# A change to a kernel

A Trainium2 kernel in raw Bass. Each change is traced through the code before it is run; then its result is given, and at the end why.

## The inputs

From the reference program:

~~~python
D_MODEL = 1024
BATCH = 1
SEQ = 4096
DEPTH = 1
HEAD_DIM = 64
ROT_DIM = HEAD_DIM // 4
ROPE_THETA = 500000.0
BLOCK = 128
N_MEM = 256
D_MIX = D_MODEL
C_HEADS = 4
C_W = C_HEADS * HEAD_DIM
A_Q_HEADS = (D_MIX - C_W) // (2 * HEAD_DIM)
A_KV_HEADS = 2
A_GROUP = A_Q_HEADS // A_KV_HEADS
A_W = A_Q_HEADS * HEAD_DIM
A_KV_W = A_KV_HEADS * HEAD_DIM
A_WINDOW = 128
B_HEADS = A_Q_HEADS
B_W = B_HEADS * HEAD_DIM
B_CONFIGS = ((128, 1), (512, 4), (2048, 16))
RMS_EPS = 1e-6
IN_WIDTHS = (A_W, A_KV_W, A_KV_W, A_W,
             B_W, B_W, B_W, B_W,
             C_W, C_W)
D_IN = sum(IN_WIDTHS)
IN_SPLITS = tuple(int(s) for s in np.cumsum(IN_WIDTHS)[:-1])
kernel_name = "hybrid_swa_sink_dilated_memxattn_layer"
_drawn_inputs = setup_inputs
def setup_inputs(seed: int = 0) -> dict:
    key = jax.random.key(seed)
    ks = jax.random.split(key, 10)
    f32 = jnp.float32
    x = jax.random.normal(ks[0], (BATCH, SEQ, D_MODEL), f32)
    mem = jax.random.normal(ks[1], (BATCH, N_MEM, D_MODEL), f32)
    pre_norm = 1.0 + 0.02 * jax.random.normal(ks[2], (DEPTH, D_MODEL), f32)
    w_in = jax.random.normal(ks[3], (DEPTH, D_MODEL, D_IN), f32) * D_MODEL ** -0.5
    sink_a = 0.5 * jax.random.normal(ks[4], (DEPTH, A_Q_HEADS), f32)
    mem_norm = 1.0 + 0.02 * jax.random.normal(ks[5], (DEPTH, D_MODEL), f32)
    w_mem_kv = jax.random.normal(ks[6], (DEPTH, D_MODEL, 2 * C_W), f32) * D_MODEL ** -0.5
    w_out = jax.random.normal(ks[7], (DEPTH, D_MIX, D_MODEL), f32) * D_MIX ** -0.5
    post_norm = 1.0 + 0.02 * jax.random.normal(ks[8], (DEPTH, D_MODEL), f32)
    return {"x": x, "mem": mem, "pre_norm": pre_norm, "w_in": w_in,
            "sink_a": sink_a, "mem_norm": mem_norm, "w_mem_kv": w_mem_kv,
            "w_out": w_out, "post_norm": post_norm}
def setup_inputs(seed=0):
    import zlib
    import numpy as np
    out = dict(_drawn_inputs(seed))
    spreads = {}
    factors = {'sink_a': 8.0, 'mem_norm': 5.989, 'post_norm': 4.222}
    for name, (base, spread) in spreads.items():
        noise = np.random.default_rng([zlib.crc32(name.encode()), seed]).standard_normal(out[name].shape)
        drawn = base * np.exp(spread * noise) if base else spread * noise
        out[name] = __import__('jax').numpy.asarray(drawn.astype(out[name].dtype))
    for name, factor in factors.items():
        out[name] = (out[name] * factor).astype(out[name].dtype)
    return out
~~~

## The kernel

This version passes the check below. Parts that the changes do not touch are left out, as marked.

~~~python
import itertools
from collections import namedtuple
from contextlib import ExitStack
import concourse.bass as bass
from concourse import mybir
F32 = mybir.dt.float32
F32R = mybir.dt.float32r
ALU = mybir.AluOpType
ACT = mybir.ActivationFunctionType
P = 128
D = 1024
KD = D // P
SEQ = 4096
NMEM = 256
HD = 64
CHUNK = 512
HALF = SEQ // 2
NCH = HALF // CHUNK
# ... lines 19 to 25 left out
MEM_TILES = (20, 21)
QK_ROWS = 1536
# ... lines 28 to 34 stand in the diff
    with ExitStack() as ctx:
        sb = lambda n, s, d=F32: ctx.enter_context(nc.sbuf_tensor("p_" + n, s, d))
        sem = lambda n: ctx.enter_context(nc.semaphore("p_" + n))
# ... lines 38 to 40 left out
        KH = KD // 2
        NJ = 7
        NP = len(PAIRS)
# ... lines 44 to 72 left out
        ps_t = ctx.enter_context(nc.psum_tensor("p_ps_t", [P, 2, CHUNK], F32))
# ... lines 74 to 79 left out
        mem = m_all[:, 0:2 * D].rearrange("p (t d) -> p t d", d=D)
# ... lines 81 to 105 left out
        def number(g, j):
            return NJ * g + (FIRST.index(j) if g == 0 else j)
# ... lines 108 to 188 left out
        def slots(body, first=0):
# ... lines 190 to 870 left out
    by = q[:, 0, :].rearrange("p (r a) -> p r a", a=P)
# ... lines 872 to 875 left out
def natural_queries(nc, q, place, copied):
    by = q[:, 0, :].rearrange("p (r a) -> p r a", a=P)
    nc.gpsimd.tensor_copy(q[:, place, :].rearrange("p (b r a) -> p b r a", r=16, a=8),
                          by.rearrange("p r (b a) -> p b r a", a=8)).then_inc(copied, 1)
def by_residue(k):
    return k.rearrange("p (r a) -> p r a", r=16)
def named(**things):
    return namedtuple("Named", list(things))(**things)
class Unit:
    def __init__(self, kind, q, k, keys, tiles, out, column):
        self.kind = kind
        self.q, self.k, self.keys = q, k, keys
        self.tiles, self.out, self.column = tiles, out, column
def units_of(kind, s):
    def far(r):
        return Unit("r16", r, r, 256 if s else 128, [("v16", 0, r), ("v16", 1, r)][0 if s else 0:2 if s else 1], r % 4, r)
# ... lines 892 to 898 stand in the diff
        n = 16 * s + b
        tiles = [("v1", m // 16, m % 16) for m in (n - 1, n) if m >= 0]
        return Unit("r1", b, n, P * len(tiles), tiles, b % 4, (32 if kind == "B" else 0) + b)
# ... lines 902 to 913 left out
    place, at = {"r16": lambda: (0, u.q), "r4": lambda: (1, 4 * u.q[1] + u.q[0]),
                 "r1": lambda: (2 if s is None else 1 + s, u.q), "mem": lambda: (s, u.q)}[u.kind]()
    return q[:, place, at * P:(at + 1) * P]
def keys_of(k, u):
    if u.kind == "mem":
        return k
    by = by_residue(k)
# ... lines 921 to 926 left out
def place_of(bank, u):
    if u.kind in ("r16", "mem"):
        return bank[:, u.out * P:(u.out + 1) * P]
    by = bank.rearrange("p (r a) -> p r a", a=32)
    if u.kind == "r4":
        return by[:, 4 * u.out:4 * u.out + 4, :].rearrange("p i (b a) -> p b i a", a=8)
# ... lines 933 to 940 stand in the diff
    PLANS = [units_of(kind, s) for s in range(2)]
    FLAT = [[u for g in plan for u in g] for plan in PLANS]
    NU = len(FLAT[0])
    NP = NU // 2
    NG = len(PLANS[0])
# ... lines 946 to 952 stand in the diff
    bank_of = []
    at = 0
# ... lines 955 to 960 left out
    def ge(eng, sem, value):
        if not isinstance(value, int) or value > 0:
            eng.wait_ge(sem, value)
    sem = lambda n: ctx.enter_context(nc.semaphore(kind + "_" + n))
    q, k_hi, k_lo, v, pT, ident = buf.q, buf.k_hi, buf.k_lo, buf.v, buf.pT, buf.ident
# ... lines 966 to 985 stand in the diff
    gate_loaded = [sem(f"y_free_gate_loaded{b}") for b in range(2)]
    y_stored = [sem("y_stored0"), buf.last_stored if kind == "C" else sem("y_stored1")]
    mask_loaded = sem("mask_loaded") if prev else None
    scores_ready, max_ready, sums_ready = sem("scores_ready"), sem("max_ready"), sem("sums_ready")
    weighted, turned, turned_copied = sem("weighted"), sem("turned"), sem("turned_copied")
# ... lines 991 to 1002 stand in the diff
    def number(phase):
        return phase[0] * 2 + phase[1]
    def copied_by(p):
        return COPIES * p + (1 if kind == "B" else 0)
    TOTAL = 2 * heads * NP
    def loads(sp):
# ... lines 1009 to 1038 left out
        def load_k(h, s, parts=("hi", "lo")):
# ... lines 1040 to 1080 left out
        def load_gate(h, s):
            if h > 0:
                sp.wait_ge(y_stored[s], 32 * h)
            elif prev:
                sp.wait_ge(prev.y_stored[s], 32 * prev.heads)
            for g in range(2):
                sp.dma_start(gate[g * HD:(g + 1) * HD, s, :], stored_half(sc["gate"], h, s, g)).then_inc(gate_loaded[s], 16)
        def load_mask():
            sp.wait_ge(prev.max_ready, prev.TOTAL - prev.NP + 8)
            sp.dma_start(buf.masks["B16"], io["maskA"]).then_inc(mask_loaded, 16)
        def store(h, s):
            sp.wait_ge(done_sem, (h * 2 + s) * NC + NC)
# ... lines 1093 to 1109 stand in the diff
    def natural_part(p, g):
        return (q[:, 1 + p % 2, g * CHUNK:(g + 1) * CHUNK].rearrange("p (b r a) -> p b r a", r=16, a=8),
                by_residue(q[:, 0, :])[:, :, 32 * g:32 * g + 32].rearrange("p r (b a) -> p b r a", a=8).bitcast(F32))
    def tensor_parts(pe):
        def scores(phase, slot):
            h, s = phase
            n = number(phase) * NP + slot
            if slot == 0:
                p = number(phase)
                if kind == "C":
                    pe.wait_ge(q_loaded[s], 32 * h + 32)
# ... lines 1121 to 1142 left out
            if prev and isinstance(h, int) and h + s == 0 and slot < NS:
                if slot < prev.NS:
                    pe.wait_ge(prev.max_ready, prev.TOTAL - prev.NS + 1 + slot)
                if slot == 3 and prev.kind == "B":
                    pe.wait_ge(prev.coef_ready, prev.phases)
# ... lines 1148 to 1151 left out
            for j in range(2):
                u = FLAT[s][2 * slot + j]
                out = ps_s[:, slot % NS, j, 2 * P - u.keys:]
                w = queries_of(q, u, {"B": None, "A": s, "C": number(phase) % 3}[kind])
# ... lines 1156 to 1178 stand in the diff
            if e == 0:
                if kind == "C":
                    pe.wait_ge(v_loaded[0], 16 * heads)
                elif kind == "A":
# ... lines 1183 to 1189 left out
            first = 2 * e in first_of
# ... lines 1191 to 1198 left out
            for at in range(2):
                for j in range(2):
# ... lines 1201 to 1205 left out
                    tile += 2 * h if kind == "C" else 0
                    last = nc.tensor.matmul(place_of(ps_o[j * HD:(j + 1) * HD, bank % 2, :], u),
# ... lines 1208 to 1211 left out
        def turn(phase, e):
# ... lines 1213 to 1215 left out
            if prev and isinstance(p, int) and p == 0 and e < 2:
                pe.wait_ge(prev.turned_copied, prev.TOTAL + e - 1)
            ge(pe, turned_copied, p * NP + e - 1)
            for j in range(2):
                u = FLAT[s][2 * e + j]
                for at in range(2 - len(u.tiles), 2):
# ... lines 1222 to 1228 stand in the diff
            dve.wait_ge(coef_ready, 1)
        C1 = 1 if kind == "A" else 0
        def scores(phase, slot):
# ... lines 1232 to 1234 left out
            dve.wait_ge(scores_ready, n + 1)
            if prev and isinstance(h, int) and h == 0:
                dve.wait_ge(prev.turned, prev.TOTAL - (1 - s) * prev.NP - NP + slot + 1)
# ... lines 1238 to 1241 left out
            for j in range(2):
                u = FLAT[s][2 * slot + j]
                a = 2 * P - u.keys
                start = sink[:, 1, h:h + 1] if kind == "A" else 3e38
# ... lines 1246 to 1252 stand in the diff
            if (slot, place) == (1, 0):
# ... lines 1254 to 1347 stand in the diff
        def finish_rest(phase, d):
            if kind == "B" and last_of.get(d, -1) >= MERGED:
                c = last_of[d] - MERGED
                add_far(c, 1).then_inc(bank_read, 1)
        def add_far(c, g):
            bank = ps_o[:, (MERGED + c) % 2, :].rearrange("p (u r a) -> p u r a", u=4, a=32)
            far = y16.rearrange("p (u r) a -> p u r a", u=2)
            whole = summed.rearrange("p u (r a) -> p u r a", a=32)
            rows = slice(g * HD, (g + 1) * HD)
            for of in range(2):
                last = nc.vector.tensor_tensor(
# ... lines 1359 to 1361 left out
        def finish_bank(phase, d, c):
# ... lines 1363 to 1368 left out
            if kind == "C":
                by = gate[:, s, c * CHUNK:(c + 1) * CHUNK]
            else:
                by = gate[:, s, :].rearrange("p (r a) -> p r a", a=HD)[:, :, 32 * c:32 * c + 32]
                bank = bank.rearrange("p (u r a) -> p u r a", u=4, a=32)
                by = by.rearrange("p (u r) a -> p u r a", u=4)
# ... lines 1375 to 1378 left out
            else:
                nc.vector.tensor_tensor(by, bank, by, ALU.mult).then_inc(bank_read, 1)
        def gated(phase, d):
            if kind != "B" or last_of.get(d, -1) < MERGED:
                return
            h, s = phase
            c = last_of[d] - MERGED
# ... lines 1386 to 1392 stand in the diff
            p = number(phase)
            act.wait_ge(max_ready, p * NP + slot + 1)
            for j in range(2):
# ... lines 1396 to 1412 stand in the diff
            p = number(phase)
            act.wait_ge(turned, p * NP + e + 1)
            if prev and isinstance(p, int) and p == 0 and e < 4:
                act.wait_ge(prev.values_done, prev.TOTAL + e - 3)
            ge(act, values_done, p * NP + e - 3)
            a = [2 * P - FLAT[s][2 * e + j].keys for j in range(2)]
            if a[0] == a[1]:
                nc.scalar.activation(pT[:, e % 4, :, a[0]:], ps_t[:, e % 2, :, a[0]:],
                                     ACT.Copy).then_inc(turned_copied, 1)
            else:
                nc.scalar.activation(pT[:, e % 4, 0, a[0]:], ps_t[:, e % 2, 0, a[0]:], ACT.Copy)
                nc.scalar.activation(pT[:, e % 4, 1, a[1]:], ps_t[:, e % 2, 1, a[1]:],
                                     ACT.Copy).then_inc(turned_copied, 1)
        def keep(phase, d):
            if not 0 <= last_of.get(d, -1) < MERGED:
                return
            p, g = number(phase), last_of[d]
            act.wait_ge(values_done, p * NP + d + 1)
# ... lines 1431 to 1458 stand in the diff
        sp.dma_start(ahead.yT[:, b, k:k + 4, :], sc["y"][k * P:(k + 4) * P, bass.ts(i, n)].rearrange(
            "(k p) n -> p k n", p=P)).then_inc(ahead.y_loaded[b], 16)
def attend_stage(nc, io, sc, early, probs, ahead):
    with ExitStack() as ctx:
        sb = lambda n, shape, d=F32: ctx.enter_context(nc.sbuf_tensor("a_" + n, shape, d))
        NU = B_UNITS
        sb("early_places", [P, 3 * HALF + 2 * SEQ + FIXED])
        buf = named(
            early=early, last_stored=ahead.last_stored,
            q=early.q,
            k_hi=early.k_hi, k_lo=early.k_lo,
            v={n: sb(n, [P, 2, 16, HD]) for n in ("v16", "v4", "v1")},
# ... lines 1471 to 1481 stand in the diff
        CONSTS = 16 * (3 + len(MASKS))
        groups = []
        for kind in "BAC":
            groups.append(head_group(nc, io, sc, kind, buf, ctx, groups[-1] if groups else None))
        def slots_of(a, c, b, d):
# ... lines 1487 to 1491 left out
            keep = c.g.TAIL if a else 0
# ... lines 1493 to 1505 left out
        def tensor_round(a, c, b, d):
            for i, slot in enumerate(slots_of(a, c, b, d)):
                for v in slot.new:
                    a.parts.scores(a.phase, v)
                if slot.pair:
# ... lines 1511 to 1517 stand in the diff
        def vector_round(a, c, b, d):
            for i, slot in enumerate(slots_of(a, c, b, d)):
                if c:
                    c.parts.exchange(c.phase, i, 0)
                if slot.ahead:
                    x, e = slot.ahead
                    x.parts.scale(x.phase, e)
                if c:
# ... lines 1526 to 1533 stand in the diff
                if slot.four_before:
                    x, e = slot.four_before
                    x.parts.finish_rest(x.phase, e)
                if slot.five_before:
                    x, e = slot.five_before
# ... lines 1539 to 1544 stand in the diff
                    c.parts.exchange(c.phase, i)
                if slot.pair:
                    x, e = slot.pair
                    x.parts.copy(x.phase, e)
                if slot.three_before:
                    x, e = slot.three_before
# ... lines 1551 to 1558 stand in the diff
                parts = parts_of(g)
                for h, s in itertools.product(range(g.heads), range(2)):
                    a = named(g=g, parts=parts, phase=(h, s))
                    round_(a, c, b, d)
                    c, b, d = a, c, b
            round_(None, c, b, d)
        with nc.Block() as block:
            @block.sync
            def _(sp):
                for b in range(4):
                    sp.wait_ge(early.a_stored[b], early.stored[b])
                B, A, C = (g.loads(sp) for g in groups)
# ... lines 1571 to 1664 left out
            def _(pool):
                B, A, C = groups
                half = KD // 2
                def load_sum(n):
                    pool.wait_ge(A.scores_ready, 6 * A.NP)
                    pool.dma_start(ahead.w_sums[n], sc["w_sums"][n * P:(n + 1) * P, :].rearrange(
                        "p (k n) -> p k n", n=CHUNK)).then_inc(ahead.w_sums_moved, 16)
                def load_w(n):
                    pool.wait_ge(B.done_sem, B.phases * NC)
# ... lines 1674 to 1679 stand in the diff
                for n in range(3):
                    pool.wait_ge(C.done_sem, (1 + n) * NC)
                    load_w(n)
                for g in (B, A):
                    for b in range(2):
                        pool.wait_ge(g.y_stored[b], 32 * g.heads)
                pool.wait_ge(C.y_stored[0], 32 * C.heads)
def finish_stage(nc, io, sc, out, ahead):
    with ExitStack() as ctx:
        sb = lambda n, s, d=F32: ctx.enter_context(nc.sbuf_tensor("f_" + n, s, d))
        sem = lambda n: ctx.enter_context(nc.semaphore("f_" + n))
        TW, KH = 256, KD // 2
# ... lines 1692 to 1760 left out
        with nc.Block() as block:
# ... lines 1762 to 1803 left out
                def copy(i, b):
                    act.wait_ge(multiplied, NM * i + 1)
                    if late(i):
                        act.wait_ge(lower_ready, i - 1)
                    nc.scalar.activation(v[:, b, :], ps[:, b, 0, :], ACT.Copy).then_inc(copied, 1)
# ... lines 1809 to 1923 left out
            def _(pe):
                def pair(i, b):
                    for n, j in enumerate(order(i)):
# ... lines 1927 to 1934 left out
                        for k in range(KH):
                            nc.tensor.matmul(bank, y_hi[:, j, k, :], w_hi_at(j, k), start=j < 4 and k == 0, stop=False, skip_group_check=True)
                            nc.tensor.matmul(bank, y_hi[:, j, k, :], w_lo_at(j, k), start=False, stop=False, skip_group_check=True)
                            last = nc.tensor.matmul(bank, y_lo[:, j, k, :], w_hi_at(j, k), start=False, stop=k == KH - 1,
                                                    skip_group_check=True)
                        last.then_inc(multiplied, 1)
# ... lines 1941 to 1945 left out
def build(nc, io, out):
    scratch = lambda n, s, d=F32: nc.dram_tensor("scratch_" + n, s, d, kind="Internal").ap()
    sc = {
        "qk_hi": scratch("qk_hi", [QK_ROWS, SEQ]), "qk_lo": scratch("qk_lo", [QK_ROWS, SEQ]), "w_s": scratch("w_s", [len(PAIRS), 4, P, CHUNK]),
# ... lines 1950 to 1955 stand in the diff
        with ExitStack() as places:
            places.enter_context(nc.sbuf_tensor("probs0", [P, 2 * SEQ], F32))
# ... lines 1958 to 1961 left out
            k_hi, k_lo = (places.enter_context(nc.sbuf_tensor(n, [P, SEQ], F32R)) for n in ("k_hi", "k_lo"))
            fixed = places.enter_context(nc.sbuf_tensor("fixed", [P, FIXED], F32))
            places.enter_context(nc.sbuf_tensor("far_and_middle_values", [P, SEQ], F32))
            w0_hi = places.enter_context(nc.sbuf_tensor("w0_hi", [P, KD // 2, CHUNK], F32R))
        with ExitStack() as places:
            places.enter_context(nc.sbuf_tensor("probs_and_q", [P, 3 * SEQ * 2 + 3 * HALF], F32))
            w_sums = [places.enter_context(nc.sbuf_tensor(f"w_sum{n}", [P, KD // 2, CHUNK], F32)) for n in range(1, 5)]
        at = list(itertools.accumulate([P] + [2 * P] * len(MASKS) + [SEL]))
        consts = named(ident=fixed[:, 0:P], masks={kind: fixed[:, at[i]:at[i + 1]] for i, kind in enumerate(MASKS)},
                       sel=fixed[:, at[3]:at[4]], sink=fixed[:, at[4]:at[4] + 12].rearrange("p (a n) -> p a n", a=2))
        early = named(later_keys=later_keys, consts=consts, consts_loaded=sem("consts_loaded"), q=q, k_hi=k_hi, k_lo=k_lo, q_loaded=sem("q_loaded"), q_copied=sem("q_copied"), k_loaded=[sem(f"k_loaded{s}") for s in range(2)],
                      a_stored=[sem(f"a_stored{b}") for b in range(4)], stored=[])
        sem = lambda n: ctx.enter_context(nc.semaphore("f_" + n))
        differences = named(w_loaded=sem("w_loaded"), w_made=sem("w_made"), w_sums_moved=sem("w_sums_moved"))
        project_stage(nc, io, sc, early, differences)
        probs = ctx.enter_context(nc.sbuf_tensor("probs", [P, 2, B_UNITS, 2 * P], F32))
# ... lines 1978 to 2001 left out
    half, row, a = np.arange(2)[:, None, None], np.arange(16)[None, :, None], np.arange(P)[None, None, :]
# ... lines 2003 to 2005 left out
def constants():
    import numpy as np
    rot = HD // 4
    inv = (np.float32(500000.0) ** (-np.arange(0, rot, 2, dtype=np.float32) / np.float32(rot))).astype(np.float32)
# ... lines 2010 to 2019 left out
    def mask(q, k, inclusive):
        q, k = q[:, None], k[None, :]
# ... lines 2022 to 2029 stand in the diff
            "sel": sel, "ident": np.eye(P, dtype=np.float32)}
def channels(kind, n):
    def group(part, heads):
        first = [h * HD if h < 8 else 1024 + (h - 8) * HD for h in heads]
# ... lines 2034 to 2040 left out
    if kind == "P":
        parts = ((1, 0), (2, 0), (3, 0), (1, 1), (2, 1), (3, 1))[2 * n:2 * n + 2]
        return [group(part, range(8 * i, 8 * i + 8)) for part, i in parts]
    return [tile({"C": MEM_TILES, "V": V_TILES, "G": GATE_TILES}[kind][2 * n + t]) for t in range(2)]
# ... lines 2045 to 2065 left out
~~~

## The check

Each version is built for the chip and then run in the instruction-level simulator with its race detector on. The run must end, and the outputs must be finite and agree with the reference within bounds. A version can fail by a data race, a semaphore race, a deadlock, NaN or inf, wrong values, a read of memory that it has not written, or a refusal by the build. The simulator fills memory that was never written with NaN and refuses most reads of bytes that still belong to an earlier tile.

## Change 1, to the kernel above

~~~diff
--- before.py
+++ after.py
@@ -28,7 +28,7 @@
 QA, KA, QB, KB, QC = 0, 384, 512, 896, 1280
 B_UNITS = 48
 MASKS = ("B16", "B4", "B1")
-SEL = 28 + NCH * P
+SEL = 24
 FIXED = 12 * P
 SWAP = [*range(8, 16), *range(8), *range(24, 32), *range(16, 24)]
 def project_stage(nc, io, sc, early, ahead):
@@ -892,7 +892,7 @@
     def middle(c, r):
         n = NCH * s + c
         tiles = [("v4", m // NCH, (m % NCH) * 4 + r) for m in (n - 1, n) if m >= 0]
-        return Unit("r4", (c, r), (n, r), P * len(tiles), tiles, r, 16 + 4 * c + r)
+        return Unit("r4", (c, r), (n, r), P * len(tiles), tiles, r, 16 + 4 * r + c)
     def near(b):
         if kind == "C":
             return Unit("mem", b, 0, 2 * P, [("v1", 0, 0), ("v1", 0, 1)], b % 4, b)
@@ -933,8 +933,6 @@
     return by[:, :, 8 * u.out:8 * u.out + 8]
 def head_group(nc, io, sc, kind, buf, ctx, prev):
     heads = {"A": 6, "B": 6, "C": 4}[kind]
-    Q_SLOTS = {1: 0, 3: 1, 5: 2, 7: 3}
-    N_SLOTS = {2: 0, 4: 1, 6: 2, 8: 3}
     Q_ORDER = {8: 1, 9: 2, 10: 3, 11: 4}
     q_row = {"A": QA, "B": QB, "C": QC}[kind]
     y_row = {"A": 0, "B": 384, "C": 768}[kind]
@@ -946,7 +944,7 @@
     EARLY = 13 if kind == "B" else 1
     COPIES = {"B": 4, "A": 4, "C": 0}[kind]
     NS = 3 if kind == "B" else 4
-    TAIL = 18 if kind == "B" else 4
+    TAIL = 14 if kind == "B" else 4
     kinds_v = {"A": ["v1"], "B": ["v16", "v4", "v1"], "C": ["v1"]}[kind]
     last_of = {}
     first_of = {}
@@ -966,20 +964,19 @@
     if kind == "C":
         k_hi, k_lo = (buf.v["v4"][:, i, :, :].rearrange("p t n -> p (t n)").bitcast(F32R) for i in range(2))
         v = {"v1": v["v16"]}
-    probs, stat, coef, work = (buf.probs[:, :, B_UNITS - NU:, :], buf.stat[:, :, :, 0:NU], buf.coef[:, :, 0:NU],
+    probs, stat, coef, work = (buf.probs[:, :, B_UNITS - NU:, :], buf.stat, buf.coef[:, :, 0:NU],
                                buf.work[:, :, 0:NU])
     sink, sel, moved = buf.sink, buf.sel, buf.moved
     masks = {"A": {"r1": buf.masks["B16"]}, "C": {"mem": buf.masks["B4"]},
              "B": {"r16": buf.masks["B16"], "r4": buf.masks["B4"], "r1": buf.masks["B1"]}}[kind]
-    gate, picked = buf.gate, buf.picked
+    gate, middles = buf.gate, buf.middles
     y16, summed = buf.probs[:, 0, 0:8, 0:P], buf.probs[:, 0, 8:12, 0:P]
-    sel16, col16, col4 = sel[:, 0:8], sel[:, 8:24], sel[:, 24:28]
-    group4 = sel[:, 28:].rearrange("p (b n) -> p b n", n=P)
+    sel16, col16 = sel[:, 0:8], sel[:, 8:24]
     ps_s, ps_t, ps_o, ps_x = buf.ps_s, buf.ps_t, buf.ps_o, buf.ps_s[:, 3, :, :].rearrange("p a n -> p (a n)")
     q_loaded = [sem(f"q_loaded{s}") for s in range(2)] if kind == "C" else sem("q_loaded")
     q_copied = buf.early.q_copied if kind == "B" else sem("q_copied") if kind == "A" else None
     natural_copied = sem("natural_copied") if kind == "B" else None
-    k_loaded = [[sem(f"k_loaded{i}{s}") for s in range(2)] for i in range(2)]
+    k_loaded = [[sem(f"k_loaded{i}{s}") for s in range({"A": 2, "B": 2 - 2 * i, "C": 1 - i}[kind])] for i in range(2)]
     later_keys = buf.early.later_keys
     v_loaded = [sem(f"v_loaded{s}") for s in range(2)]
     far_v_loaded = [sem(f"far_v_loaded{s}") for s in range(2)] if kind == "B" else None
@@ -991,12 +988,21 @@
     values_done = sem("values_done")
     bank_read = sem("bank_read")
     coef_ready = sem("coef_ready")
-    step, exps_ready = sem("step"), sem("exps_ready")
+    step, exps_ready = (sem("step"), sem("exps_ready")) if kind != "C" else (None, None)
     if kind == "B":
         kept, y_ready, shifted = sem("kept"), sem("y_ready"), sem("shifted")
         spread, gathered, spread_back, gathered_back = sem("spread"), sem("gathered"), sem("spread_back"), sem("gathered_back")
+        weights_ready, middle_stored, middle_loaded, middle_back = (sem(n) for n in (
+            "weights_ready", "middle_stored", "middle_loaded", "middle_back"))
     done_sem = y_ready if kind == "B" else bank_read
-    DVE_STEPS = 8 if kind == "B" else 1
+    DVE_STEPS = 5
+    def stat_of(s, x, u):
+        n = {"r16": lambda: 16 * x + u.q, "r4": lambda: 32 + 8 * u.q[1] + 4 * x + u.q[0],
+             "r1": lambda: (64 if kind == "B" else 0) + 16 * x + u.q, "mem": lambda: 16 * x + u.q}[u.kind]()
+        return stat[:, s, n:n + 1]
+    def near_stat(s, x):
+        first = (64 if kind == "B" else 0) + 16 * x
+        return stat[:, s, first:first + 16]
     def stored_half(of, h, s, g):
         at = s * HALF + g * HALF // 2
         return of[bass.ds(y_row + h * HD, HD), at:at + HALF // 2]
@@ -1093,17 +1099,6 @@
             for g in range(2):
                 sp.dma_start(stored_half(sc["y"], h, s, g), gate[g * HD:(g + 1) * HD, s, :]).then_inc(y_stored[s], 16)
         return named(store=store, q=load_q, k=load_k, v=load_v, gate=load_gate, mask=load_mask, memory=load_memory)
-    def copy_natural(eng, phase, slot, copy):
-        n = number(phase)
-        for p, first in ((0, 1), (1, 10)) if n == 0 else ((n + 1, 2),):
-            if first <= slot < first + 2 and p < 2 * heads:
-                if slot == first:
-                    eng.wait_ge(q_loaded, 32 * p + 32)
-                    if p < 2:
-                        eng.wait_ge(prev.scores_ready, prev.TOTAL)
-                    else:
-                        eng.wait_ge(scores_ready, (p - 1) * NP)
-                copy(p, slot - first)
     def natural_piece(g):
         return (q[:, 2, g * CHUNK:(g + 1) * CHUNK].rearrange("p (b r a) -> p b r a", r=16, a=8),
                 by_residue(q[:, 0, :])[:, :, 32 * g:32 * g + 32].rearrange("p r (b a) -> p b r a", a=8))
@@ -1156,23 +1151,16 @@
                 nc.tensor.matmul(out, w, keys_of(keys_hi, u), start=True, stop=False)
                 last = nc.tensor.matmul(out, w, keys_of(keys_lo, u), start=False, stop=True)
             last.then_inc(scores_ready, 1)
-        def exchange(phase, slot):
-            p, s = number(phase), phase[1]
-            if kind == "B" and slot == 4:
-                pe.wait_ge(spread, p + 1)
+        def gather(phase, slot):
+            if kind == "B" and slot == 11:
+                pe.wait_ge(spread, number(phase) + 1)
                 for x in range(2):
-                    nc.tensor.matmul(ps_x[:, 16 * x:16 * x + 16], moved[:, x, :], col16, start=True, stop=True)
-                for b in range(NCH):
-                    last = nc.tensor.matmul(ps_x[:, 128 + 32 * b:160 + 32 * b].rearrange("p (x n) -> p x n", x=2), group4[:, b, :],
-                                            stat[:, s, :, 16:32], start=True, stop=True)
+                    last = nc.tensor.matmul(ps_x[:, 16 * x:16 * x + 16], moved[:, x, :], col16, start=True, stop=True)
                 last.then_inc(gathered, 1)
-            if kind == "B" and slot == 13:
-                pe.wait_ge(spread_back, p + 1)
-                nc.tensor.matmul(ps_x[:, 64:80], moved[:, 2, :], col16, start=True, stop=True)
-                for r in range(NCH):
-                    last = nc.tensor.matmul(ps_x[:, 256 + 16 * r:272 + 16 * r], group4[:, r, :], work[:, 7, 16:32],
-                                            start=True, stop=True)
-                last.then_inc(gathered_back, 1)
+        def give_back(phase, slot):
+            if kind == "B" and slot == 7:
+                pe.wait_ge(spread_back, number(phase) + 1)
+                nc.tensor.matmul(ps_x[:, 64:80], moved[:, 2, :], col16, start=True, stop=True).then_inc(gathered_back, 1)
         def times_values(phase, e):
             h, s = phase
             p = number(phase)
@@ -1222,7 +1210,7 @@
                     last = nc.tensor.transpose(ps_t[:, e % 2, j, at * P:(at + 1) * P],
                                                probs[:, s, 2 * e + j, at * P:(at + 1) * P], ident[:])
             last.then_inc(turned, 1)
-        return named(scores=scores, exchange=exchange, turn=turn, times_values=times_values)
+        return named(scores=scores, gather=gather, give_back=give_back, turn=turn, times_values=times_values)
     def vector_parts(dve):
         if kind == "A":
             nc.vector.tensor_scalar(sink[:, 1, :], sink[:, 0, :], -1.0, None, ALU.mult).then_inc(coef_ready, 1)
@@ -1246,7 +1234,7 @@
                 last = nc.vector.tensor_tensor_reduce(
                     out=probs[:, s, 2 * slot + j, a:], in0=ps_s[:, slot % NS, j, a:], in1=masks[u.kind][:, a:],
                     scale=-SCALE, scalar=start, op0=ALU.add, op1=ALU.min,
-                    accum_out=stat[:, s, 0, u.column:u.column + 1])
+                    accum_out=stat_of(s, 0, u))
             last.then_inc(max_ready, 1)
         def inverse(phase, slot, place):
             p, s = number(phase), phase[1]
@@ -1254,94 +1242,76 @@
                 dve.wait_ge(sums_ready, p * NP + NP)
                 if kind == "A":
                     dve.wait_ge(exps_ready, p + 1)
-                    nc.vector.tensor_tensor(work[:, 1, :], work[:, 0, :], stat[:, s, 1, :], ALU.add).then_inc(step, 1)
+                    nc.vector.tensor_tensor(work[:, 1, :], work[:, 0, :], near_stat(s, 1), ALU.add).then_inc(step, 1)
                     dve.wait_ge(step, p + 1)
-                nc.vector.reciprocal(coef[:, s, :], work[:, 1, :] if kind == "A" else stat[:, s, 1, :]).then_inc(coef_ready, 1)
+                nc.vector.reciprocal(coef[:, s, :], work[:, 1, :] if kind == "A" else near_stat(s, 1)).then_inc(coef_ready, 1)
         def exchange(phase, slot, place):
             p, s = number(phase), phase[1]
             at = (slot, place)
             done = p * DVE_STEPS
-            m1 = stat[:, s, 0, 32:48]
-            x = ps_x[:, 0:64].rearrange("p (a x n) -> p a x n", a=2, x=2)
+            far = ps_x[:, 0:32].rearrange("p (x b) -> p x b", x=2)
+            middle = middles.rearrange("p (b x c) -> p x c b", x=2, c=NCH)
+            by_chunk = lambda of: of.rearrange("p (c b) -> p c b", b=NCH)
             low, ex, inv = work[:, 1, 0:16], work[:, 3, :], work[:, 6, 0:16]
             if at == (1, 2):
+                dve.wait_ge(gathered, p + 1)
+                nc.vector.tensor_tensor(work[:, 0, 0:16], far[:, 0, :], near_stat(s, 0), ALU.min).then_inc(step, 1)
+            if at == (2, 0):
+                dve.wait_ge(step, done + 1)
+                dve.wait_ge(middle_loaded, 64 * p + 64)
+                nc.vector.tensor_tensor(by_chunk(low), middle[:, 0, :, :], by_chunk(work[:, 0, 0:16]), ALU.min).then_inc(step, 1)
+            if at == (2, 1):
+                dve.wait_ge(step, done + 2)
+                nc.vector.tensor_tensor(work[:, 2, 0:16], low, far[:, 0, :], ALU.subtract)
+                nc.vector.tensor_tensor(by_chunk(work[:, 2, 16:32]), by_chunk(low), middle[:, 0, :, :], ALU.subtract)
+                nc.vector.tensor_tensor(work[:, 2, 32:48], low, near_stat(s, 0), ALU.subtract).then_inc(shifted, 1)
+            if at == (4, 0):
+                dve.wait_ge(exps_ready, p + 1)
                 dve.wait_ge(sums_ready, p * NP + NP)
-                nc.vector.tensor_tensor(moved[:, 0:2, :].rearrange("p x (r a) -> p x r a", a=8),
-                                        stat[:, s, :, 0:16].unsqueeze(3).broadcast_to([P, 2, 16, 8]),
-                                        sel16.unsqueeze(1).unsqueeze(1).broadcast_to([P, 2, 16, 8]), ALU.mult).then_inc(spread, 1)
-            if at == (5, 2):
-                dve.wait_ge(gathered, p + 1)
-                nc.vector.tensor_tensor(picked[:, 0:128].rearrange("p (n r) -> p n r", r=NCH),
-                                        ps_x[:, 128:256].rearrange("p (n r) -> p n r", r=NCH),
-                                        col4.unsqueeze(1).broadcast_to([P, 32, NCH]), ALU.mult).then_inc(step, 1)
-                nc.vector.tensor_tensor(work[:, 0, 0:16], x[:, 0, 0, :], m1, ALU.min).then_inc(step, 1)
-            if at == (6, 0):
-                dve.wait_ge(step, done + 1)
-                nc.vector.reduce_sum(ps_x[:, 32:64].rearrange("p (n b) -> p b n", b=NCH),
-                                     picked[:, 0:128].rearrange("p (b n r) -> p b n r", b=NCH, r=NCH),
-                                     mybir.AxisListType.X).then_inc(step, 1)
-            if at == (6, 1):
+                nc.vector.tensor_tensor(work[:, 4, 0:16], ex[:, 0:16], far[:, 1, :], ALU.mult)
+                nc.vector.tensor_tensor(by_chunk(work[:, 4, 16:32]), by_chunk(ex[:, 16:32]), middle[:, 1, :, :], ALU.mult)
+                nc.vector.tensor_tensor(work[:, 4, 32:48], ex[:, 32:48], near_stat(s, 1), ALU.mult).then_inc(step, 1)
+            if at == (4, 1):
                 dve.wait_ge(step, done + 3)
-                nc.vector.tensor_tensor(low, x[:, 1, 0, :], work[:, 0, 0:16], ALU.min).then_inc(step, 1)
-            if at == (6, 2):
-                dve.wait_ge(step, done + 4)
-                nc.vector.tensor_tensor(work[:, 2, 0:32].rearrange("p (a n) -> p a n", a=2),
-                                        low.unsqueeze(1).broadcast_to([P, 2, 16]), x[:, :, 0, :], ALU.subtract)
-                nc.vector.tensor_tensor(work[:, 2, 32:48], low, m1, ALU.subtract).then_inc(shifted, 1)
-            if at == (9, 0):
-                dve.wait_ge(exps_ready, p + 1)
-                nc.vector.tensor_tensor(work[:, 4, 0:32].rearrange("p (a n) -> p a n", a=2),
-                                        ex[:, 0:32].rearrange("p (a n) -> p a n", a=2), x[:, :, 1, :], ALU.mult)
-                nc.vector.tensor_tensor(work[:, 4, 32:48], ex[:, 32:48], stat[:, s, 1, 32:48], ALU.mult).then_inc(step, 1)
-            if at == (9, 1):
-                dve.wait_ge(step, done + 5)
                 nc.vector.reduce_sum(work[:, 5, 0:16], work[:, 4, :].rearrange("p (a n) -> p n a", a=3),
                                      mybir.AxisListType.X).then_inc(step, 1)
-            if at == (9, 2):
-                dve.wait_ge(step, done + 6)
+            if at == (4, 2):
+                dve.wait_ge(step, done + 4)
                 nc.vector.reciprocal(inv, work[:, 5, 0:16]).then_inc(step, 1)
-            if at == (10, 0):
-                dve.wait_ge(step, done + 7)
+            if at == (5, 0):
+                dve.wait_ge(step, done + 5)
+                nc.vector.tensor_tensor(work[:, 7, 0:16], ex[:, 0:16], inv, ALU.mult)
+                nc.vector.tensor_tensor(work[:, 7, 16:32].rearrange("p (b c) -> p c b", c=NCH), by_chunk(ex[:, 16:32]),
+                                        by_chunk(inv), ALU.mult).then_inc(weights_ready, 1)
                 nc.vector.tensor_tensor(coef[:, s, 32:48], ex[:, 32:48], inv, ALU.mult)
-                nc.vector.tensor_tensor(work[:, 7, 0:32].rearrange("p (a n) -> p a n", a=2),
-                                        ex[:, 0:32].rearrange("p (a n) -> p a n", a=2),
-                                        inv.unsqueeze(1).broadcast_to([P, 2, 16]), ALU.mult).then_inc(shifted, 1)
-            if at == (10, 1):
-                dve.wait_ge(shifted, 2 * p + 2)
+            if at == (5, 1):
+                dve.wait_ge(weights_ready, p + 1)
                 nc.vector.tensor_tensor(moved[:, 2, :].rearrange("p (n a) -> p n a", a=8),
                                         work[:, 7, 0:16].unsqueeze(2).broadcast_to([P, 16, 8]),
                                         sel16.unsqueeze(1).broadcast_to([P, 16, 8]), ALU.mult).then_inc(spread_back, 1)
-            if at == (14, 0):
+            if at == (9, 0):
                 dve.wait_ge(gathered_back, p + 1)
-                nc.vector.tensor_tensor(picked[:, 0:64].rearrange("p (n b) -> p n b", b=NCH),
-                                        ps_x[:, 256:320].rearrange("p (n b) -> p n b", b=NCH),
-                                        col4.unsqueeze(1).broadcast_to([P, 16, NCH]), ALU.mult).then_inc(step, 1)
-                nc.vector.tensor_copy(coef[:, s, 0:16], ps_x[:, 64:80])
-            if at == (14, 1):
-                dve.wait_ge(step, done + 8)
-                nc.vector.reduce_sum(coef[:, s, 16:32].rearrange("p (c r) -> p r c", r=NCH),
-                                     picked[:, 0:64].rearrange("p (r c b) -> p r c b", r=NCH, b=NCH),
-                                     mybir.AxisListType.X).then_inc(coef_ready, 1)
+                nc.vector.tensor_copy(coef[:, s, 0:16], ps_x[:, 64:80]).then_inc(coef_ready, 1)
+        def spread_far(phase, slot):
+            if kind != "B" or slot != 9:
+                return
+            p, s = number(phase), phase[1]
+            dve.wait_ge(sums_ready, p * NP + 8)
+            nc.vector.tensor_tensor(moved[:, 0:2, :].rearrange("p x (r a) -> p x r a", a=8),
+                                    stat[:, s, 0:32].rearrange("p (x r) -> p x r", x=2).unsqueeze(3).broadcast_to([P, 2, 16, 8]),
+                                    sel16.unsqueeze(1).unsqueeze(1).broadcast_to([P, 2, 16, 8]), ALU.mult).then_inc(spread, 1)
         def scale(phase, e):
             h, s = phase
             p = number(phase)
             if e == 0:
                 dve.wait_ge(coef_ready, p + 1 + C1)
+            if kind == "B" and e == 8:
+                dve.wait_ge(middle_back, 64 * p + 64)
             for j in range(2):
                 u = FLAT[s][2 * e + j]
                 place = probs[:, s, 2 * e + j, 2 * P - u.keys:]
                 last = nc.vector.tensor_scalar(place, place, coef[:, s, u.column:u.column + 1], None, ALU.mult)
             last.then_inc(weighted, 1)
-        def copy_queries(phase, slot):
-            p = number(phase)
-            if kind == "B" and slot in N_SLOTS and p > 0:
-                if N_SLOTS[slot] == 0:
-                    dve.wait_ge(q_loaded, 32 * p)
-                    dve.wait_ge(scores_ready, p * NP)
-                nc.vector.tensor_copy(*natural_piece(N_SLOTS[slot])).then_inc(natural_copied, 1)
-            if kind == "A":
-                copy_natural(dve, phase, slot, lambda p, g: nc.vector.tensor_copy(
-                    *natural_part(p, 2 + g)).then_inc(q_copied, 1))
         def finish(phase, d):
             if last_of.get(d, -1) >= MERGED:
                 finish_bank(phase, d, last_of[d] - MERGED)
@@ -1386,7 +1356,7 @@
             dve.wait_ge(bank_read, number(phase) * NC + c + 1)
             by = gate[:, s, :].rearrange("p (u r a) -> p u r a", u=4, a=HD)[:, :, :, 32 * c:32 * c + 32]
             nc.vector.tensor_tensor(by, summed.rearrange("p u (r a) -> p u r a", a=32), by, ALU.mult).then_inc(y_ready, 1)
-        return named(scores=scores, exchange=exchange if kind == "B" else inverse, scale=scale, finish=finish, finish_rest=finish_rest, gated=gated, copy_queries=copy_queries)
+        return named(scores=scores, exchange=exchange if kind == "B" else inverse, spread_far=spread_far, scale=scale, finish=finish, finish_rest=finish_rest, gated=gated)
     def scalar_parts(act):
         def scores(phase, slot):
             h, s = phase
@@ -1396,17 +1366,17 @@
                 u = FLAT[s][2 * slot + j]
                 place = probs[:, s, 2 * slot + j, 2 * P - u.keys:]
                 last = nc.scalar.activation(place, place, ACT.Exp, scale=-1.0,
-                                            bias=stat[:, s, 0, u.column:u.column + 1],
-                                            accum_out=stat[:, s, 1, u.column:u.column + 1])
+                                            bias=stat_of(s, 0, u),
+                                            accum_out=stat_of(s, 1, u))
             last.then_inc(sums_ready, 1)
         def exchange(phase, slot):
             p, s = number(phase), phase[1]
             if kind == "A" and slot == 0:
                 act.wait_ge(max_ready, p * NP + NP)
-                nc.scalar.activation(work[:, 0, :], stat[:, s, 0, :], ACT.Exp,
+                nc.scalar.activation(work[:, 0, :], near_stat(s, 0), ACT.Exp,
                                      bias=sink[:, 0, phase[0]:phase[0] + 1]).then_inc(exps_ready, 1)
-            if kind == "B" and slot == 7:
-                act.wait_ge(shifted, 2 * p + 1)
+            if kind == "B" and slot == 3:
+                act.wait_ge(shifted, p + 1)
                 nc.scalar.activation(work[:, 3, :], work[:, 2, :], ACT.Exp).then_inc(exps_ready, 1)
         def copy(phase, e):
             h, s = phase
@@ -1431,28 +1401,50 @@
             ge(act, bank_read, p * NC)
             nc.scalar.activation(y16[:, 4 * g:4 * g + 4, :], ps_o[:, g % 2, :].rearrange("p (u n) -> p u n", n=P),
                                  ACT.Copy).then_inc(kept, 1)
-        def copy_queries(phase, slot):
-            if kind == "A":
-                copy_natural(act, phase, slot, lambda p, g: nc.scalar.activation(
-                    *natural_part(p, g), ACT.Copy).then_inc(q_copied, 1))
+        return named(scores=scores, exchange=exchange, copy=copy, keep=keep)
+    def pool_parts(pool):
+        def gather(phase):
+            p, s = number(phase), phase[1]
+            pool.wait_ge(sums_ready, p * NP + 20)
+            pool.dma_start(sc["middle_stats"], stat[:, s, 32:64]).then_inc(middle_stored, 16)
+            pool.wait_ge(middle_stored, 32 * p + 16)
+            for b in range(NCH):
+                pool.dma_start(middles[:, 8 * b:8 * b + 8],
+                               sc["middle_stats"][32 * b:32 * b + 32, :].rearrange("j (r e) -> r j e", r=NCH)).then_inc(middle_loaded, 16)
+        def give_back(phase):
+            p, s = number(phase), phase[1]
+            pool.wait_ge(weights_ready, p + 1)
+            pool.dma_start(sc["middle_weights"], work[:, 7, 16:32]).then_inc(middle_stored, 16)
+            pool.wait_ge(middle_stored, 32 * p + 32)
+            for r in range(NCH):
+                pool.dma_start(coef[:, s, 16 + 4 * r:20 + 4 * r],
+                               sc["middle_weights"][32 * r:32 * r + 32, :].rearrange("j (b c) -> b j c", c=NCH)).then_inc(middle_back, 16)
+        def cast(phase):
             p = number(phase)
-            if kind != "B" or slot not in Q_SLOTS or isinstance(p, int) and p == 0:
-                return
-            i = Q_SLOTS[slot]
-            if i == 0:
-                act.wait_ge(scores_ready, p * NP)
-                act.wait_ge(q_loaded, 32 * p)
-            by = by_residue(q[:, 0, :])
-            to = q[:, 1, i * CHUNK:(i + 1) * CHUNK].rearrange("p (b i a) -> p b i a", i=4, a=8)
-            of = by[:, 4 * i:4 * i + 4, :].rearrange("p i (b a) -> p b i a", a=8)
-            nc.scalar.activation(to, of.bitcast(F32), ACT.Copy).then_inc(q_copied, 1)
-        return named(scores=scores, exchange=exchange, copy=copy, keep=keep, copy_queries=copy_queries)
+            if kind == "B" and p > 0:
+                pool.wait_ge(q_loaded, 32 * p)
+                pool.wait_ge(scores_ready, p * NP)
+                for i in range(4):
+                    nc.gpsimd.tensor_copy(q[:, 1, i * CHUNK:(i + 1) * CHUNK].rearrange("p (b i a) -> p b i a", i=4, a=8),
+                                          by_residue(q[:, 0, :])[:, 4 * i:4 * i + 4, :].rearrange(
+                                              "p i (b a) -> p b i a", a=8).bitcast(F32)).then_inc(q_copied, 1)
+                for g in range(4):
+                    nc.gpsimd.tensor_copy(*natural_piece(g)).then_inc(natural_copied, 1)
+            if kind == "A" and p < 2 * heads:
+                pool.wait_ge(q_loaded, 32 * p + 32)
+                if p < 2:
+                    pool.wait_ge(prev.scores_ready, prev.TOTAL)
+                else:
+                    pool.wait_ge(scores_ready, (p - 1) * NP)
+                for g in range(4):
+                    nc.gpsimd.tensor_copy(*natural_part(p, g)).then_inc(q_copied, 1)
+        return named(gather=gather, give_back=give_back, cast=cast)
     return named(
         kind=kind, heads=heads, phases=2 * heads, NP=NP, NS=NS, TAIL=TAIL, EARLY=EARLY, TOTAL=TOTAL,
         scores_ready=scores_ready, values_done=values_done, max_ready=max_ready, turned=turned,
         turned_copied=turned_copied, bank_read=bank_read, coef_ready=coef_ready, done_sem=done_sem, y_stored=y_stored,
         q_copied=q_copied, copied_by=copied_by, natural_copied=natural_copied,
-        loads=loads, tensor_parts=tensor_parts, vector_parts=vector_parts, scalar_parts=scalar_parts)
+        loads=loads, tensor_parts=tensor_parts, vector_parts=vector_parts, scalar_parts=scalar_parts, pool_parts=pool_parts)
 def load_y(sp, sc, ahead, i, b, rows=(0, KD // 2)):
     n = ahead.yT.shape[3]
     for k in rows:
@@ -1471,11 +1463,11 @@
             gate=sb("gate", [P, 2, HALF // 2]),
             probs=probs,
             pT=sb("pT", [P, 4, 2, 2 * P]),
-            stat=sb("stat", [P, 2, 2, NU]),
+            stat=sb("stat", [P, 2, 2 * NU]),
             coef=sb("coef", [P, 2, NU]),
             masks=early.consts.masks, ident=early.consts.ident, sink=early.consts.sink, sel=early.consts.sel,
             work=sb("work", [P, 8, NU]),
-            moved=sb("moved", [P, 3, P]), picked=sb("picked", [P, P]),
+            moved=sb("moved", [P, 3, P]), middles=sb("middles", [P, 32]),
             ps_s=ctx.enter_context(nc.psum_tensor("a_ps_s", [P, 4, 2, 2 * P], F32)),
             ps_t=ctx.enter_context(nc.psum_tensor("a_ps_t", [P, 2, 2, 2 * P], F32)),
             ps_o=ctx.enter_context(nc.psum_tensor("a_ps_o", [P, 2, CHUNK], F32)))
@@ -1511,7 +1503,9 @@
                     x, e = slot.pair
                     x.parts.turn(x.phase, e)
                 if c:
-                    c.parts.exchange(c.phase, i)
+                    c.parts.give_back(c.phase, i)
+                for v in slot.new:
+                    a.parts.gather(a.phase, v)
                 if slot.two_before and slot.two_before[1] % 2:
                     for x, e in (slot.three_before, slot.two_before):
                         x.parts.times_values(x.phase, e)
@@ -1526,8 +1520,6 @@
                     c.parts.exchange(c.phase, i, 1)
                 for v in slot.new:
                     a.parts.scores(a.phase, v)
-                if a:
-                    a.parts.copy_queries(a.phase, i)
                 if slot.three_before:
                     x, e = slot.three_before
                     x.parts.finish(x.phase, e)
@@ -1539,6 +1531,8 @@
                     x.parts.gated(x.phase, e)
                 if c:
                     c.parts.exchange(c.phase, i, 2)
+                for v in slot.new:
+                    a.parts.spread_far(a.phase, v)
         def scalar_round(a, c, b, d):
             for i, slot in enumerate(slots_of(a, c, b, d)):
                 if c:
@@ -1551,8 +1545,18 @@
                     x.parts.keep(x.phase, e)
                 for v in slot.new:
                     a.parts.scores(a.phase, v)
-                if a:
-                    a.parts.copy_queries(a.phase, i)
+        def pool_round(a, c, b, d):
+            if a and a.g.kind == "B":
+                a.parts.cast(a.phase)
+                if c:
+                    c.parts.give_back(c.phase)
+                a.parts.gather(a.phase)
+            elif a and a.g.kind == "A":
+                n = 2 * a.phase[0] + a.phase[1]
+                if n == 0:
+                    a.parts.cast((0, 0))
+                    c.parts.give_back(c.phase)
+                a.parts.cast(((n + 1) // 2, (n + 1) % 2))
         def rounds(eng, round_, parts_of):
             c = b = d = None
             for g in groups:
@@ -1674,6 +1678,7 @@
                     rows, at = ((0, 0), (half, 0), (half, CHUNK))[n]
                     pool.dma_start((ahead.b11, ahead.b21, ahead.b22)[n], io["w_out"][rows * P:(rows + half) * P, at:at + CHUNK].rearrange(
                         "(k p) n -> p k n", p=P)).then_inc(ahead.w_loaded, 16)
+                rounds(pool, pool_round, lambda g: g.pool_parts(pool))
                 for n in range(4):
                     pool.wait_ge(A.done_sem, (9 + n) * NC)
                     load_sum(n)
@@ -1950,6 +1955,7 @@
         **{n: scratch(n, [SEQ, len(V_TILES) * P]) for n in ("v16", "v4", "v1")}, "gate": scratch("gate", [D, SEQ]), "y": scratch("y", [D, SEQ]),
         "mk_hi": scratch("mk_hi", [256, NMEM]), "mk_lo": scratch("mk_lo", [256, NMEM]),
         "mv": scratch("mv", [NMEM, 256]), "w_sums": scratch("w_sums", [4 * P, KD // 2 * CHUNK]),
+        "middle_stats": scratch("middle_stats", [P, 32]), "middle_weights": scratch("middle_weights", [P, 16]),
     }
     with ExitStack() as ctx:
         sem = lambda n: ctx.enter_context(nc.semaphore("e_" + n))
@@ -2022,8 +2028,7 @@
         return np.concatenate([np.where(k >= q if inclusive else k > q, 0.0, NEG), np.where(k <= q, 0.0, NEG)], 1).astype(np.float32)
     j = p[:, None]
     n = lambda m: np.arange(m)[None, :]
-    sel = np.concatenate([j % 8 == n(8), j // 8 == n(16), j // 32 == n(4)]
-                         + [j == 32 * b + n(P) % 32 for b in range(NCH)], 1).astype(np.float32)
+    sel = np.concatenate([j % 8 == n(8), j // 8 == n(16)], 1).astype(np.float32)
     order = token_order()
     return {"cos": cos[:, order], "sin": sin[:, order], "maskB16": mask(at16, at16, True), "maskB4": mask(at4q, at4k, True),
             "maskB1": mask(at1, at1, True), "maskA": mask(at1, at1, False), "maskC": np.zeros((P, 2 * P), np.float32),
~~~

### Trace

**1. The hunks, in order.**
- `SEL` becomes 24 and the constants shrink to match.
- The r4 `column` becomes `16 + 4 * r + c`, and `TAIL` for B goes from 18 to 14.
- `stat` becomes `[P, 2, 96]`, indexed by `stat_of` and `near_stat`. `middles` replaces `picked`.
- `k_loaded` is trimmed, `step`/`exps_ready` are None for C, and four new semaphores serve B. `DVE_STEPS` is 5.
- PE: `gather` (slot 11 of `a`) and `give_back` (slot 7 of `c`) write `ps_x`.
- DVE: `exchange` is rewritten and `spread_far` is added. The DVE and ACT query copies go.
- Pool: `gather` and `give_back` carry the middle statistics through DRAM, and `cast` copies the queries.

**2. Does the middle permutation keep its meaning?** Unit (c, r) has query partition 32·bl + 8·i + a. Near block 4c + bl holds the same token at 32r + 8i + a. `stat_of` puts r4 at 32 + 8r + 4x + c. The load for b takes `"j (r e) -> r j e"`, so `middles[32r+j, 8b+4x+c]` is stat[32b+j, 32+8r+4x+c]. The view `(b x c) -> p x c b` against `by_chunk` (c b) matches near column 4c+b. Going back, work[7] index 16+4b+c at partition 32r+j lands in `coef` column 16+4r+c at partition 32b+j, which is the new `column`. The values agree.

**3. The far path.** `moved` holds stat[p, r] where p%8 == a, and `col16` selects p//8 == b, so the output at (8r+a, b) is stat[8b+a, r]. The return is the mirror image. `far` reads `ps_x[:, 0:32]`, exactly what is written. One PSUM input per DVE instruction, and Pool touches only SBUF and DRAM, as the Trainium skill's PSUM page requires.

**4. Constants, shapes, names.** 128 + 768 + 24 + 12 = 932 columns, inside `FIXED` = 1536. `stat` reaches 64 + 32 = 96, its width. For C, the None semaphores are never used by `inverse`. The DMAs pair [128, 8] with [4, 32, 8] and [128, 4] with [4, 32, 4]: element counts agree. The Trainium skill does not say whether the builder accepts unequal shapes, so this stays a small open risk.

**5. `step` counts.** Increments come at (1,2), (2,0), (4,0), (4,1), (4,2): five per phase. Waits are done+1 to done+5 in that order. For p = 11 they run from 56 to 60. They agree.

**6. DMA semaphores.** `middle_stored`: Pool waits 32p+16 and 32p+32 after each single store, so only one store is in flight. `middle_loaded`: four loads, DVE waits 64p+64. The next four come after `give_back(p)`, which waits `weights_ready`, issued after that DVE wait. `middle_back` is awaited at `e == 8`; the placement of `scale` lies in left-out lines, but the next store waits for the next phase's `weights_ready`. No partial count is mixed, under the full-16 rule of the skill's DMA page.

**7. Pool order.** Round p+1 of B does `cast(p+1)`, `give_back(p)`, `gather(p+1)`. `cast` needs only earlier scores and loaded queries. `gather(p)` precedes `cast(p+1)`, so (2,0) is fed. In A, n=0 casts phase 0, gives back B's phase 11, casts phase 1; n=11 asks for phase 12, which `p < 2 * heads` skips. Four increments per phase still match `COPIES`. No cycle appears.

**8. PSUM bank of `ps_x`.** PE's `give_back` follows `spread_back` at (5,1), after the far reads at (4,0). `gather` of the next phase waits for `spread`, incremented by `spread_far` at `new` slot 9, after the copy at (9,0) if `new` runs with the slot index. `slots_of` is left out, so that last order is not fully visible. A's slot 3 waits for B's `coef_ready`, incremented by the last read of `ps_x`.

**9. Who orders the near minima before (1,2)?** The read is `nc.vector.tensor_tensor(work[:, 0, 0:16], far[:, 0, :], near_stat(s, 0), ALU.min)`. Its sole explicit wait is `dve.wait_ge(gathered, p + 1)`. The columns 64 to 79 are written through `accum_out=stat_of(s, 0, u)` by `scores`, whose completion is `max_ready`. `gathered` comes from PE at slot 11 of the same phase's scoring round, behind `spread`, behind `sums_ready >= p*NP + 8`. It vouches for slots 0 to 7 only. Near units come after the far ones, so their completion is not in that chain.

The removed code had `dve.wait_ge(sums_ready, p * NP + NP)` at (1, 2), ahead of the read of `m1` at (5, 2). That covered all 24 slots, since ACT waits for `max_ready` first. The new code places that wait at (4, 0), after the reads at (1,2) and (2,1).

**10. Could another wait cover it?** In a B-to-B round, if `new` runs with the slot index, slot 1's scores wait on PE. Reuse of three banks would require `max_ready` up to (p+1)*24 - 1, which leaves slot 23 of phase p uncovered.

For p = 11 the following round is A's. The old DVE copied A's queries at slots 1 and 2 after that slot's `scores`, and A's scores need those copies. So in the passing order A's first DVE score could not stand in slots 0 to 2, and `slots_of` is unchanged apart from `TAIL`. Then no score wait intervenes before (1,2). `scale` waits only at e = 0 and e = 8; `finish` waits only at bank ends. With the tail near e = 10 neither seems due, though the exact pairs are in left-out lines.

**11. Is program order on one engine enough?** Completion in order lets a later increment vouch for earlier writes, as with `shifted` on the last of three. But a read needs some wait that has observed it. The skill's VectorE page says the DRAIN does not make a same-engine read-after-write safe, and gives a semaphore as a remedy; it also says one intervening DVE instruction removed the measured staleness, so the values would likely be right. The kernel itself waits on its own `step` even where `scale` and `scores` stand between, as from (2,0) to (2,1). A detector that asks for a semaphore edge finds none for slot 23's `stat` columns.

**12. Other same-engine reads.** `spread_far` waits for `sums_ready` + 8 before reading far stats: covered. (4,0) has the full `sums_ready` wait. (5,1) waits `weights_ready`. `scale` waits `coef_ready`, incremented after `coef[:, s, 32:48]`. Pool's `gather` waits +20; whether the middles end by slot 19 rests on a left-out order.

**13. Weighing.** Layout, counts and Pool ordering close. The standing fault is the unordered read of `near_stat(s, 0)` at (1,2) against `scores`' accumulator writes, since its covering wait moved to (4,0). The forecast is a data race on `stat`. The doubt is whether left-out slot waits cover it, or whether the detector accepts queue order on VectorE.

Verdict before the run: it fails with a data race (chance of passing: 36 in 100).

### Result

The version failed with a data race.

~~~text
RaceCondition: Single-core race (core 0)
READ(a_stat) without proper synchronization with prior op WRITE(a_stat) which is DVE instruction #875, but this READ is only synchronized with DVE instructions through #874.
Prior Instruction I-19266 : DVE TENSOR_TENSOR_REDUCE_ADD_MIN out=[dt.float32@probs_set+11776:[[24576, 128], [1, 256]], dt.float32@a_stat_set+71:[[192, 128], [1, 1]]] in=[dt.float32@a_ps_s_set+1024:[[2048, 128], [1, 256]], dt.float32@fixed_set+640:[[1536, 128], [1, 256]], 300000000000000000000000000000000000000, -0.125] isa_opcode=174 verify=True op_name=TENSOR_TENSOR_REDUCE_ADD_MIN rd1_en=True subdim=0 shape=CustomDveShape.TTSS imm2=0.0 row=1 perf_max=0 stateful=False 
Current Instruction I-19277 : DVE TensorTensor wait:S[B_gathered]>=1 out=[dt.float32@a_work_set:[[384, 128], [1, 16]]] in=[dt.float32@a_ps_s_set+1536:[[2048, 128], [1, 16]], dt.float32@a_stat_set+64:[[192, 128], [1, 16]]] op=AluOpType.min  update:S[B_step]++1
~~~

## Trying a fix

Step 9 found this fault. I-19277 is the minimum at (1, 2), waiting only for `B_gathered`. I-19266, DVE #875, writes column 71 (near block 7, slot 23) of the 64 to 79 read, and the synchronisation ends at #874. The minimum needs `max_ready` for all `NP` slots of its phase.

~~~diff
--- before.py
+++ after.py
@@ -1256,4 +1256,5 @@
             if at == (1, 2):
                 dve.wait_ge(gathered, p + 1)
+                dve.wait_ge(max_ready, p * NP + NP)
                 nc.vector.tensor_tensor(work[:, 0, 0:16], far[:, 0, :], near_stat(s, 0), ALU.min).then_inc(step, 1)
             if at == (2, 0):
~~~

`max_ready` rises on the last write of each slot, so `p * NP + NP` covers every near minimum of phase p, and the `step` chain carries that to (2, 1). Those scores stand earlier in VectorE's order, so no cycle arises. Later increments follow the counted ones on the same engine. No count or space changes. The remaining risk is a second fault, hidden so far, in the Pool transfers or in query reloads whose waits are left out. Chance of passing: 80 in 100.

The patched version passed the check.

The run confirms that waiting for `max_ready` before the minimum at (1, 2) removes the race, and no second fault showed; the patched version was not run on a chip. The patch cures the fault: the read now has an edge behind all its phase's reductions. The late `sums_ready` wait at (4, 0) and the rest of the change stay. VectorE gives up starting that minimum before its last reduction completes. The printed lines show no other place to mend.

## Why change 1 failed

A read must be synchronised with every prior write of its bytes, even when one engine does both; the rule comes from the message.

The passing kernel held `dve.wait_ge(sums_ready, p * NP + NP)` at (1, 2), ahead of the read of `m1`. ACT waits for `max_ready` before its sums, so all 24 slots were covered.

The Trainium skill's VectorE page says that the DRAIN does not secure a same-engine read-after-write, but that one intervening DVE op removed the staleness it measured. Unit 47's reduction stands between the named pair, so for unit 46 likely only the checker objects. Unit 47 is itself in the uncovered slot 23, and what stands between it and the read is in left-out lines, so whether a chip would read a stale value there is open; neither version was run on a chip.

The trace in hindsight. The forecast was right. Steps 9 and 10 decided it: `gathered` does not vouch for slot 23, and no other wait before (1, 2) does. The message agrees.

Two details are false, without changing the forecast. Step 9 says that `gathered` vouches for slots 0 to 7 only, but `spread` is incremented by a DVE instruction that `vector_round` issues after the scores of slot 9, so by step 11's own rule the earlier scores, through slot 9, are covered as well. Step 11 puts `scores` between (2,0) and (2,1), but in `vector_round` `scores` comes after place 1, so of the two only `scale` can stand there.

Step 10's bank reuse, its reading of `slots_of`, and the slot order in steps 8 and 12 rested on left-out lines. Its A-round argument at p = 11 was not needed: the message shows `B_gathered` at 1, phase 0. Step 11's doubt is settled: the detector does not accept queue order on VectorE. The unequal DMA shapes of step 4 and Pool's +20 wait of step 12 stand unchanged in the patched version, so this check accepts both.

To carry over. When a rewrite moves a full-count wait later and splits a read off to an earlier point, check that the remaining wait covers the last slot's writes, including writes made by the same VectorE queue.
